# A change to a kernel

A Trainium2 kernel in raw Bass for eight cores. Each change is traced through the code before it is run; then its result is given, and at the end why.

## The inputs

From the reference program:

~~~python
D_MODEL = 1024
BATCH = 8
SEQ = 2048
DEPTH = 2
PLE_DIM = 256
HEAD_DIM = 64
N_HEADS_A = 8
N_HEADS_B = 8
N_KV_B = 2
DILATED_PATTERNS = ((128, 1), (512, 4), (2048, 16))
WINDOW_B = 128
NUM_BUCKETS = 32
MAX_DISTANCE = 1024
D_FF = ((8 * D_MODEL + 3 * 256 - 1) // (3 * 256)) * 256
RMS_EPS = 1e-6
NEG_INF = -1e30
WIDTH_A = N_HEADS_A * HEAD_DIM
WIDTH_BQ = N_HEADS_B * HEAD_DIM
WIDTH_BKV = N_KV_B * HEAD_DIM
IN_SPLITS = (WIDTH_A, WIDTH_A, WIDTH_A, WIDTH_BQ, WIDTH_BKV, WIDTH_BKV, D_MODEL, D_MODEL)
D_IN = sum(IN_SPLITS)
kernel_name = "hybrid_dilated_window_gqa_encoder"
def setup_inputs(seed: int = 0) -> dict:
    key = jax.random.key(seed)
    ks = jax.random.split(key, 24)
    f32 = jnp.float32
    def nrm(k_, shape, scale):
        return jax.random.normal(k_, shape, f32) * scale
    def gain(k_, shape):
        return 1.0 + 0.05 * jax.random.normal(k_, shape, f32)
    return {
        "x": nrm(ks[0], (BATCH, SEQ, D_MODEL), 1.0),
        "p": nrm(ks[1], (DEPTH, BATCH, SEQ, PLE_DIM), 1.0),
        "rel_table": nrm(ks[2], (NUM_BUCKETS, N_HEADS_A + N_HEADS_B), 0.1),
        "norm_mix_g": gain(ks[3], (DEPTH, D_MODEL)),
        "w_in": nrm(ks[4], (DEPTH, D_MODEL, D_IN), D_MODEL ** -0.5),
        "qnorm_a_g": gain(ks[5], (DEPTH, HEAD_DIM)),
        "knorm_a_g": gain(ks[6], (DEPTH, HEAD_DIM)),
        "qnorm_b_g": gain(ks[7], (DEPTH, HEAD_DIM)),
        "knorm_b_g": gain(ks[8], (DEPTH, HEAD_DIM)),
        "sink_b": nrm(ks[9], (DEPTH, N_HEADS_B), 0.5),
        "w_branch_a": nrm(ks[10], (DEPTH, WIDTH_A, D_MODEL), WIDTH_A ** -0.5),
        "w_branch_b": nrm(ks[11], (DEPTH, WIDTH_BQ, D_MODEL), WIDTH_BQ ** -0.5),
        "w_out": nrm(ks[12], (DEPTH, D_MODEL, D_MODEL), D_MODEL ** -0.5),
        "norm_ffn_g": gain(ks[13], (DEPTH, D_MODEL)),
        "w_ffn_gate": nrm(ks[14], (DEPTH, D_MODEL, D_FF), D_MODEL ** -0.5),
        "w_ffn_up": nrm(ks[15], (DEPTH, D_MODEL, D_FF), D_MODEL ** -0.5),
        "w_ffn_down": nrm(ks[16], (DEPTH, D_FF, D_MODEL), D_FF ** -0.5),
        "norm_ple_g": gain(ks[17], (DEPTH, D_MODEL)),
        "w_ple_gate": nrm(ks[18], (DEPTH, D_MODEL, D_MODEL), D_MODEL ** -0.5),
        "w_ple_proj": nrm(ks[19], (DEPTH, PLE_DIM, D_MODEL), PLE_DIM ** -0.5),
    }
~~~

## The kernel

This version passes the check below. Parts that the changes do not touch are left out, as marked.

~~~python
import numpy as np
import collections
from contextlib import ExitStack
import concourse.bass as bass
import concourse.mybir as mybir
from concourse.bass_utils import run_bass_kernel_spmd
F32 = mybir.dt.float32
BF16 = mybir.dt.bfloat16
AF = mybir.ActivationFunctionType
ALU = mybir.AluOpType
T = 2048
D = 1024
NCH = 8
TC = 512
NTC = 4
DFF = 2816
EPS = 1e-6
NEG = -30000.0
NVL = 36
STRIPS = [(1, 64, 64, 256), (4, 64, 64, 256), (16, 64, 0, 128), (1, 128, 128, 384)]
SBASE = [0, 256, 512, 640]
PER = [384, 384, 256, 512]
FBASE = [0, 3072, 6144, 8192]
EW = 1024
def _t5_bucket_np(rel):
    rel = np.asarray(rel, dtype=np.int64)
    half_b, max_exact = 16, 8
    sign = np.where(rel > 0, half_b, 0)
    n = np.abs(rel)
    nf = np.maximum(n, 1).astype(np.float32)
    large = max_exact + (np.log(nf / np.float32(max_exact)) / np.float32(np.log(1024 / max_exact))
                         * np.float32(half_b - max_exact)).astype(np.int32)
    large = np.minimum(large, half_b - 1)
    return sign + np.where(n < max_exact, n, large)
def _emat():
    E = np.zeros((33, len(STRIPS), 512), np.float32)
    for si, (d, half, c0, width) in enumerate(STRIPS):
        m = np.arange(512)
        rel = m - (width - 1 - c0)
        code = np.where(np.abs(rel) <= half, _t5_bucket_np(rel * d), 32)
        E[code, si, m] = 1.0
    return E.reshape(33, len(STRIPS) * 512)
def _cst():
    c = np.zeros((128, 256), np.float32)
    c[:, 0:128] = 1.0
    c[0:64, 128:192] = 1.0
    c[64:128, 192:256] = 1.0
    return c
def build(n_layers=2):
    nc = bass.Bass("TRN2", target_bir_lowering=False, dynamic_dma_scratch_size=4096)
    def din(name, shape):
        return nc.dram_tensor(name, list(shape), F32, kind="ExternalInput").ap()
# ... lines 53 to 67 left out
    y_d = nc.dram_tensor("y", [D, T], F32, kind="ExternalOutput").ap()
    f_t = nc.dram_tensor("fscr", [1, 12288], BF16, kind="Internal")
    xs_d = nc.dram_tensor("xscr", [D, T], F32, kind="Internal").ap()
    vs_t = nc.dram_tensor("vscr", [2, T, 256], BF16, kind="Internal")
    vs_d = vs_t.ap()
    with ExitStack() as stack:
        def sb(name, shape, dt):
            return stack.enter_context(nc.sbuf_tensor(name, list(shape), dt))
        X = sb("X", [128, NTC, NCH, TC], F32)
# ... lines 77 to 79 left out
        G = sb("G", [128, 22784], BF16)
        YP = sb("YP", [128, 11264], BF16)
# ... lines 82 to 88 left out
        psb = [stack.enter_context(nc.psum_tensor(f"ps{i}", [128, 512], F32)) for i in range(8)]
        ones_b = cst_b[:, 0:128]
        bones_b = cst_b[:, 128:256]
        sem = {}
        def make(*names):
            for name in names:
                sem[name] = stack.enter_context(nc.semaphore("s_" + name))
# ... lines 96 to 113 left out
        total = collections.Counter()
        def tick(name, by=1):
            total[name] += by
            return (name, total[name])
        def at(tok):
            return sem[tok[0]], tok[1]
        def ap(base, off, dims):
            return bass.AP(base.tensor, base.offset + off, [base.ap[0]] + [list(d) for d in dims])
        def Gv(off_bytes, nbytes, dt):
            a = G[:, off_bytes // 2:(off_bytes + nbytes) // 2]
            return a if dt == BF16 else a.bitcast(dt)
        def Xb(n, off_bytes, nbytes, dt):
            a = X[:, n].rearrange("p c t -> p (c t)")[:, off_bytes // 4:(off_bytes + nbytes) // 4]
            return a if dt == F32 else a.bitcast(dt)
        def xc(c, n):
            return X[:, n, c, :]
        def hc(c, n):
            return hT[:, c, n * TC:(n + 1) * TC]
        def kp(src):
            return src.rearrange("(k p) n -> p k n", p=128)
        def W3(s, k, n, off=0):
            return ring[s][:, off:off + k * n].rearrange("p (k n) -> p k n", k=k)
# ... lines 136 to 138 left out
        acc = [Xb(2, u * 8192, 8192, F32) for u in range(2)]
        ob = [Xb(2, i * 2048, 2048, F32) for i in range(8)]
        qbT = Xb(3, 0, 16384, BF16).rearrange("p (n c t) -> p n c t", n=4, c=4)
        vt = Gv(0, 27136, BF16).rearrange("p (t f) -> p t f", f=256)
        kb = [Gv(27136 + u * 4096, 4096, BF16) for u in range(2)]
        vb = Gv(35328, 6144, BF16).rearrange("p (t f) -> p t f", f=192)
        Dn = [Gv(41472 + i * 2048, 2048, F32) for i in range(2)]
        mg = Gv(0, 16384, BF16).rearrange("p (c t) -> p c t", c=8)
        vx = Gv(16384, 8192, BF16).rearrange("p (k n) -> p k n", k=8)
        hid = Gv(0, 45056, BF16).rearrange("p (n f t) -> p n f t", n=4, f=11)
        ppT = Gv(0, 8192, BF16).rearrange("p (c t) -> p c t", c=2)
        WPP = Gv(11264, 4096, BF16).rearrange("p (k n) -> p k n", k=2)
        Emat = Gv(27136, 8192, F32)
        Fsb = Gv(35328, 4096, BF16)
        yaT = YP[:, 0:8192].rearrange("p (c t) -> p c t", c=4)
        P = [YP[:, 8192 + i * 512:8192 + (i + 1) * 512] for i in range(6)]
        Erev = [YP[:, 0:3072], YP[:, 3072:6144], YP[:, 6144:8192], Gv(27136, 8192, BF16)]
        WD = YP[:, 0:11264].rearrange("p (k n) -> p k n", k=11)
        U0, U1, ALLP = slice(0, 64), slice(64, 128), slice(0, 128)
        x_v = x_d.rearrange("(c p) t -> p c t", p=128)
        xs_v = xs_d.rearrange("(c p) t -> p c t", p=128)
        y_v = y_d.rearrange("(c p) t -> p c t", p=128)
        def qb_blk(rows, b):
            return qbT[rows, b // 4, :, (b % 4) * 128:(b % 4 + 1) * 128]
        def wab_parts(W, l, i):
            out = [(W[:, 0:4, :], kp(w_a_d[l])[:, :, i * 512:(i + 1) * 512])]
            for u in range(2):
                out.append((W[u * 64:(u + 1) * 64, 4:8, :],
                            w_b_d[l][u * 256:(u + 1) * 256, i * 512:(i + 1) * 512].rearrange("(c e) n -> e c n", e=64)))
            return out
        def weight_parts(key, s):
# ... lines 170 to 176 left out
            if kind == "A2":
                W = W3(s, 8, 512)
# ... lines 179 to 181 left out
            if kind == "QB":
                W = ring[s][:, 0:4096].rearrange("p (k c u e) -> p k c u e", k=8, c=4, u=2)
# ... lines 184 to 192 left out
            if kind == "GU":
                cb, w = key[3], key[4]
                W = ring[s][:, 0:16 * w].rearrange("p (w k n) -> p w k n", w=2, k=8)
# ... lines 196 to 198 left out
        GU = ((0, 256), (256, 256), (512, 256), (768, 256), (1024, 256), (1280, 128))
# ... lines 200 to 208 left out
        def put(kind, **kw):
            it = dict(kind=kind, **kw)
            plan.append(it)
            return it
        turn = collections.Counter()
        def rot(name, opts):
            i = turn[name]
            turn[name] += 1
            return opts[i % len(opts)]
        fills = collections.Counter()
        def bank8():
            return rot("bank8", range(8))
        def take(b, sums=False):
            fills[b] += 1
            f = fills[b]
            return dict(b=b, gate=(f"free{b}", f - 1) if f > 1 else None, full=None if sums else tick(f"full{b}"), free=(f"free{b}", f))
        scr_gate = [None] * 4
        sq_gate = [None] * 4
        den_gate = [None] * 2
        slot_of, w_at, w_gate = {}, {}, [None] * 3
        seq_pos = [0]
        def wissue(s, gate=None):
            if seq_pos[0] >= len(seq):
                return
            key = seq[seq_pos[0]]
            seq_pos[0] += 1
            slot_of[key] = s
            parts = weight_parts(key, s)
            put("wload", s=s, parts=parts, gate=gate)
            w_at[key] = tick(f"w{s}", 16 * len(parts))
        def wdone(key):
            s = slot_of.pop(key)
            wissue(s, w_gate[s])
# ... lines 242 to 244 left out
        def h_tok(k, n):
            return ("hn", h_at[n] + k + 1)
        class Fill:
            def __init__(self):
                self.q = collections.deque()
                self.credit = 0.0
            def add(self, items):
                self.q.extend(items)
            def run(self, budget):
                self.credit += budget
                while self.q and self.credit >= self.q[0][0] * 0.5:
                    c, fn = self.q.popleft()
                    self.credit -= c
                    fn()
                if not self.q:
                    self.credit = 0.0
            def drain(self):
                while self.q:
                    self.q.popleft()[1]()
                self.credit = 0.0
        squares = [None] * NTC
        def norm_a(n, pair=True):
            squares[n] = put("nsq", n=n, pair=pair, x=x_at[n], h=h_gate[n], sq=[tick("nsq"), tick("nsq")], sum=tick("npair") if pair else None)
        def norm_b(l, gcol, n, pair=True):
            ri = rot("scr", range(4))
            src = squares[n]
            h_at[n] = total["hn"]
            tick("hn", 8)
            put("norm", n=n, col=l * NVL + gcol, c0=4 if pair else 0, ready=src["sum"] if pair else src["sq"][1],
                bank=take(bank8()), ri=ri, gate=scr_gate[ri], rs=tick("rs"), hn=h_at[n])
            scr_gate[ri] = ("hn", h_at[n] + 8)
        def qk_unit(l, key, wcol, width, n, gcol, dst, banks, stat, ready):
            u = dict(l=l, n=n, gcol=l * NVL + gcol, dst=dst)
            def mm(k):
                def f():
                    if k == 0:
                        u["bank"] = take(banks())
                    s = slot_of[key]
                    put("mm", bank=u["bank"], k=k, lhsT=W3(s, 8, width)[:, k, wcol:wcol + 128], rhs=hc(k, n), h=h_tok(k, n), w=w_at[key])
                    if k == 7:
                        h_gate[n] = w_gate[s] = u["bank"]["full"]
                        si = rot("sq", range(4))
                        u["si"], u["sq"] = si, tick("usq")
                        put("usq", u=u, gate=sq_gate[si])
                return f
            def fin():
                ri = rot("scr", range(4))
                u["ri"], u["gate"], u["rs"], u["stat"], u["ready"] = ri, scr_gate[ri], tick("rs"), take(stat()), ready()
                sq_gate[u["si"]] = u["stat"]["full"]
                scr_gate[ri] = u["bank"]["free"]
                u["done"] = u["bank"]["free"]
                put("ufin", u=u)
            return [(0.216, mm(k)) for k in range(8)], (0.216, fin), u
# ... lines 298 to 314 left out
        def q_unit(l, key, wcol, width, c, n, banks, stat):
            b = c % 2
            dst = [(ALLP, qv_[b][:, n * 512:(n + 1) * 512].rearrange("p (r s) -> p r s", r=16), True)]
            out = qk_unit(l, key, wcol, width, n, 24, dst, banks, stat, lambda: region_at[b])
            pair_units[l][c].append(out[2])
            return out
        def k_unit(l, key, wcol, width, c, n, banks, stat):
            b = c % 2
            dst = [(rows, kbuf[b][u][rows, 256 + n * 512:256 + (n + 1) * 512], False) for u, rows in ((0, U0), (1, U1))]
            out = qk_unit(l, key, wcol, width, n, 25, dst, banks, stat, lambda: region_at[b])
            pair_units[l][c].append(out[2])
            return out
        def qb_unit(l, cc, n, banks, stat):
            out = qk_unit(l, ("QB", l), cc * 128, 512, n, 26, [(ALLP, qbT[:, n, cc, :], False)], banks, stat, lambda: region_at[3])
            qb_units[l][n].append(out[2])
            return out
        def kb_unit(l, n, banks, stat):
            out = qk_unit(l, ("KVB", l), 0, 256, n, 27, [(U0, kb[0][U0, n * 512:(n + 1) * 512], False),
                                                        (U1, kb[1][U1, n * 512:(n + 1) * 512], False)], banks, stat, lambda: None)
            kb_units[l].append(out[2])
            return out
# ... lines 336 to 343 left out
            def mm(i, k):
                def f():
                    if i == 0 and k == 0:
                        st["bank"] = take(banks())
                    s = slot_of[key]
                    t = 2 * tp + i
                    put("vmm", bank=st["bank"], i=i, k=k, w=w_at[key], h=h_tok(k, t // 4), end=(k == 7 and i == 1),
                        out=psb[st["bank"]["b"]][:, i * 256:(i + 1) * 256], lhsT=hT[:, k, t * 128:(t + 1) * 128], rhs=W3(s, 8, 512)[:, k, 256:512])
                    if k == 7 and i == 1:
                        h_gate[t // 4] = w_gate[s] = st["bank"]["full"]
                return f
            def fin():
                vi = rot("vst", range(4))
                put("vfin", bank=st["bank"], vi=vi, vh=vh, tp=tp, gate=vst_at[vi], place=region_at[vi // 2])
                vst_at[vi] = tick(f"vst{vi}", 16)
                vs_at[vh][vi] = vst_at[vi]
# ... lines 360 to 362 left out
            def mm(i, k):
                def f():
                    if i == 0 and k == 0:
                        st["bank"] = take(banks())
                    s = slot_of[("KVB", l)]
                    t = 4 * tq + i
                    put("vmm", bank=st["bank"], i=i, k=k, w=w_at[("KVB", l)], h=h_tok(k, tq), end=(k == 7 and i == 3),
                        out=psb[st["bank"]["b"]][:, i * 128:(i + 1) * 128], lhsT=hT[:, k, t * 128:(t + 1) * 128], rhs=W3(s, 8, 256)[:, k, 128:256])
                    if k == 7 and i == 3:
                        h_gate[tq] = w_gate[s] = st["bank"]["full"]
                return f
            def fin():
                put("vbfin", bank=st["bank"], tq=tq)
                vb_done[l][tq] = st["bank"]["free"]
            return [(0.056, mm(i, k)) for i in range(4) for k in range(8)], (0.0, fin)
        vt_at = {}
        def vt_loads(c, part, gate, clr):
            vh, co = divmod(c, 2)
            loads = []
            def go(name, dst, off, dims):
                loads.append((name, dst, bass.AP(vs_t, vh * T * 256 + co * 128 + off, [list(d) for d in dims] + [[1, 128]])))
                vt_at[name] = tick(name, 16)
# ... lines 385 to 400 left out
        def late_add(delay, fn):
            late.append((now[0] + delay, fn))
        def late_flush():
            while late:
                late.popleft()[1]()
        SB, OB = (0, 1), (2, 3)
# ... lines 407 to 436 left out
        def e_rep(h, off, width, rep):
            return Ebuf[:, h, off:off + width].unsqueeze(1).broadcast_to([128, rep, width])
        def pair_steps(l, c, fin_hook):
# ... lines 440 to 443 left out
            def vcol(u):
                return slice(128, 256) if u == 0 else slice(0, 128)
            def same(b):
                return b[:, :]
            for u in range(2):
                h = 2 * c + u
                for r0 in range(0, 16, 4):
# ... lines 451 to 458 left out
                    def post(g, u=u, r0=r0):
                        if u == 0 and r0 == 0:
                            late_flush()
                        put("sum3", g=g, u=u, r0=r0, place=region_at[2], y=("ya", total["ya"]) if total["ya"] else None)
                        acc_at[u] = g["bank"]["free"]
                        if u == 1 and r0 == 12:
                            fin_hook("p3", g["sums"])
                    steps.append(dict(qk=qk, pv=pv, ev=(4, 128, e_rep(h, 512, 128, 4)), e=2, group={"post": post}, last=True))
            for Q in range(4):
                for u in range(2):
# ... lines 469 to 472 left out
                    def p1q(b):
                        return ap(qv, qo + 8 * b, [[32, 16], [1, 8]])
                    def p1q2(b):
                        return ap(qv, qo + 8 * b, [[8, 2], [32, 16], [1, 8]])
                    def p1o(b):
                        return lambda bk, b=b: ap(bk, 8 * b, [[32, 16], [1, 8]])
                    def p1o2(b):
                        return lambda bk, b=b: ap(bk, 8 * b, [[8, 2], [32, 16], [1, 8]])
                    def k1(j):
                        return ap(kbuf[buf][u], 256 + 128 * j - 64, [[1, 128]])
                    def vn(j):
                        return [f"vt1{j // 4}"]
# ... lines 485 to 505 left out
                    def post(g, u=u, Q=Q):
                        put("sum12", g=g, u=u, Q=Q, acc=acc_at[u])
                        if u == 0:
                            dq[Q] = dict(di=rot("D", range(2)))
                            dq[Q]["gate"] = den_gate[dq[Q]["di"]]
                        d = dq[Q]
                        d[u] = g["bank"]["free"]
                        def logs():
                            d["l", u] = tick("denl")
                            put("denl", src=acc[u][U1 if u == 0 else U0, Q * 512:(Q + 1) * 512], d=d, u=u, sums=d[u])
                        late_add(3, logs)
                        if u == 1:
                            def inv():
                                d["e"] = tick("dene")
                                put("dene", d=d)
                            def fin():
                                d["y"] = tick("ya")
                                den_gate[d["di"]] = d["y"]
                                put("yafin", d=d, c=c, Q=Q)
                            late_add(4, inv)
                            late_add(6, fin)
                            fin_hook(Q, g["sums"])
                    g["post"] = post
            return steps
        def b_steps(l, sk_tok, fill_of, pre_of, batch_of):
            steps = []
            pend = []
            def fin(b, oi):
                d = dict(di=rot("D", range(2)))
                d["gate"] = den_gate[d["di"]]
                d["y"] = tick("yb")
                den_gate[d["di"]] = d["y"]
                out = []
                for u in range(2):
                    def logs(u=u):
                        d["l", u] = tick("denl")
                        put("denl", src=ob[oi[u][0]][U1 if u == 0 else U0, :], d=d, u=u, sums=oi[u][1])
                    out.append(logs)
                def inv():
                    d["e"] = tick("dene")
                    put("dene", d=d)
                out.append(inv)
                out.append(lambda: put("ybfin", d=d, b=b, oi=[oi[0][0], oi[1][0]]))
                yb_at[l].append(d["y"])
                return out
            for b in range(16):
                oi = {}
                for u in range(2):
                    kts = [kt for kt in (b - 1, b, b + 1) if 0 <= kt < 16]
                    g = {}
                    def post(g, u=u, b=b, oi=oi):
                        i = rot("ob", range(8))
                        oi[u] = (i, g["bank"]["free"])
                        put("sumb", g=g, i=i, u=u, sk=sk_tok)
                        if u == 1:
                            if b < 8:
                                for dl, f in zip((2, 3, 4, 6), fin(b, oi)):
                                    late_add(dl, f)
                            else:
                                pend.append((b, oi))
                                if batch_of(b):
                                    for it in pend:
                                        for f in fin(*it):
                                            f()
                                    del pend[:]
                    g["post"] = post
                    for kt in kts:
                        sh = 128 * (1 - (kt - b))
                        ev = Ebuf[:, 4 * u:4 * u + 4, 640 + sh:640 + sh + 128]
                        st = dict(qk=[(kb[u][:, kt * 128:(kt + 1) * 128], qb_blk(slice(0, 128), b), 0, 512)],
                                  pv=[(vb[:, kt, 0:128] if u == 0 else vb[:, kt, 64:192], 0, 512, lambda bk: bk[:, :], [])],
                                  ev=(4, 128, ev), e=3, group=g, last=(kt == kts[-1]), b=b, kt=kt)
                        st["fill"] = fill_of(b)
                        if u == 0 and kt == kts[0]:
                            st["pre"] = lambda b=b: pre_of(b)
                        steps.append(st)
            return steps
# ... lines 583 to 587 left out
        def merge_units(l, h, banks):
            out = []
            for m in range(8):
                for n2 in range(2):
                    n = 2 * h + n2
                    st = {}
                    def mm(which, k, m=m, n2=n2, n=n, st=st):
                        def f():
# ... lines 596 to 598 left out
                            if which in ("Ga", "Gb"):
                                s = slot_of[("G", l, h, m // 2)]
                                W = ring[s][:, 0:4096].rearrange("p (w k n) -> p w k n", w=2, k=8)
# ... lines 602 to 612 left out
                            else:
                                s = slot_of[("WA", l, h)]
                                W, w = W3(s, 8, 512), w_at[("WA", l, h)]
                            rhs = yaT[:, k, n * 512:(n + 1) * 512] if which == "A" else qbT[:, n, k, :]
                            put("bmm", bank=bank, k=k, lhsT=W[:, kk, (m % 4) * 128:(m % 4 + 1) * 128], rhs=rhs, w=w,
                                y=ya_at[l][n] if which == "A" else yb_at[l][4 * n + 3])
# ... lines 619 to 628 left out
                            qb_gate[0] = bank["full"]
                            done = tick("mgd")
                            put("mgb", bank=bank, ra=st["ra"], rb=st["rb"], t=st["Gb"]["free"], m=m, n2=n2)
                            mg_at[n2] = done
                            scr_gate[st["ra"]] = scr_gate[st["rb"]] = done
                            if n2 == 1:
                                if m % 2 == 1:
# ... lines 636 to 645 left out
        def load_vx(l, gate):
            parts = wab_parts(vx, l, 0)
            put("vxload", parts=parts, gate=gate)
            vx_at[0] = tick("vx", 16 * len(parts))
# ... lines 650 to 677 left out
        def run_all(units):
            for _, f in units:
                f()
        def load_x(src, n, gates, halves=(0, 1)):
            put("xload", src=src, n=n, halves=halves, gates=gates)
            new = [tick(f"xl{n}{hh}", 16) for hh in halves]
            x_at[n] = tuple(new) if len(new) == 2 else (new[0], x_at[n][1]) if halves == (0,) else (x_at[n][0], new[0])
        def store_x(dst, n):
            put("xstore", dst=dst, n=n, x=x_at[n])
            return tuple(tick(f"xst{n}{hh}", 16) for hh in range(2))
# ... lines 688 to 695 left out
        def clear_x(n, l):
            put("clrx", n=n, h=("hn", h_at[n] + 8), stores=region_at[n])
            clr_x[l][n] = tick("clr", 4)
        def clear_vt(gate, l):
            put("clrvt", gate=gate)
            clr_vt[l] = tick("clr", 6)
        def clear_kb(gates, l):
            put("clrkb", gates=gates)
            clr_kb[l] = tick("clr", 3)
        def flips(which):
            it = put("flip", which=which)
            it["act"] = tick("flipa", 1 if which == 2 else 2) if which in (0, 2) else None
            it["dve"] = tick("flipv", 2 if which == 0 else 1) if which in (0, 3) else None
            return it
        for l in range(n_layers):
            last_layer = l == n_layers - 1
            def upfront(n, l):
                run_all(weave([q_unit(l, ("A", l, 0), 0, 512, 0, n, bank8, bank8), k_unit(l, ("A", l, 0), 128, 512, 0, n, bank8, bank8),
                               v_unit(l, ("A", l, 0), 0, 2 * n, bank8), v_unit(l, ("A", l, 0), 0, 2 * n + 1, bank8)]))
# ... lines 715 to 762 left out
                def hook(part, gate, c=c):
                    if c < 3:
                        vt_loads(c + 1, part, gate, clr_vt[l])
# ... lines 766 to 772 left out
                def pre(c=c):
                    fill.drain()
                    fill.add(segs[c])
# ... lines 776 to 793 left out
            def pre_of(b):
                if b == 0:
                    fill.add(rest)
                if b == 7:
                    fill.drain()
            def batch_of(b):
                return b < 8 or b in (11, 15)
            def fill_of(b):
                return q_rest if b < 8 else q_merge
# ... lines 803 to 806 left out
            def start_merge(old=bs[first8].get("pre")):
                if old:
                    old()
                late_flush()
                fill.add(merge0)
# ... lines 812 to 846 left out
            def down(n, fb):
                for m2 in range(NCH):
                    bank = take(bank8())
                    put("down", bank=bank, n=n, m2=m2, y=hid_at[n], w=wd_at[0], x=x_at[n][m2 // 4])
                    if m2 == 3:
                        x_new[n] = bank["free"]
                x_at[n] = (x_new[n], bank["free"])
                return bank["full"]
# ... lines 855 to 940 left out
        def once():
            seen = collections.Counter()
            def new(tok):
                if tok is None or seen[tok[0]] >= tok[1]:
                    return False
                seen[tok[0]] = tok[1]
                return True
            return new
        def tensor(e):
# ... lines 950 to 957 left out
            for it in plan:
# ... lines 959 to 998 left out
                elif kind == "front":
                    st = it["st"]
                    if "pair" in st:
                        l_, c_ = st["pair"]
                        if new(pair_units[l_][c_][-1]["done"]):
                            e.wait_ge(*at(pair_units[l_][c_][-1]["done"]))
                        if new(clr_x[l_][c_ % 2]):
                            e.wait_ge(*at(clr_x[l_][c_ % 2]))
                    else:
                        l_ = st["branch_b"]
                        for u in (kb_units[l_][st["kt"] // 4], qb_units[l_][st["b"] // 4][-1]):
                            if new(u["done"]):
                                e.wait_ge(*at(u["done"]))
                        if new(clr_kb[l_]):
                            e.wait_ge(*at(clr_kb[l_]))
# ... lines 1014 to 1108 left out
        def flip_views(si_, dims, off, oo):
            width_ = STRIPS[si_][3]
            nel = 1
            for _, ct_ in dims:
                nel *= ct_
            src = ap(Erev[si_], width_ - 1 - off, [[PER[si_], 8]] + [[-a_, b_] for a_, b_ in dims])
            dst = Ebuf[:, :, SBASE[si_] + oo:SBASE[si_] + oo + nel]
            if len(dims) == 2:
                dst = dst.rearrange("p h (a b) -> p h a b", a=dims[0][1])
            return dst, src
        def scalar(e):
# ... lines 1120 to 1126 left out
            for it in plan:
# ... lines 1128 to 1171 left out
                elif kind == "denl":
# ... lines 1173 to 1175 left out
                    if new(it["sums"]):
                        e.wait_ge(*at(it["sums"]))
                    e.activation(out=Dn[d["di"]][U0 if it["u"] == 0 else U1, :], in_=it["src"], func=AF.Ln).then_inc(sem["denl"], 1)
                elif kind == "dene":
                    d = it["d"]
                    e.wait_ge(*at(d["l", 1]))
                    e.activation(out=Dn[d["di"]], in_=Dn[d["di"]], func=AF.Exp, scale=-1.0).then_inc(sem["dene"], 1)
                elif kind == "tanh":
                    bank = it["bank"]
# ... lines 1185 to 1214 left out
        def vector(e):
# ... lines 1216 to 1226 left out
            for it in plan:
# ... lines 1228 to 1233 left out
                elif kind == "norm":
# ... lines 1235 to 1237 left out
                    for c in range(NCH):
                        e.scalar_tensor_tensor(out=hc(c, n), in0=xc(c, n), scalar=vd[:, it["col"] + c:it["col"] + c + 1], in1=scr[ri][:, :],
                                               op0=ALU.mult, op1=ALU.mult).then_inc(sem["hn"], 1)
                elif kind == "ufin":
                    u = it["u"]
# ... lines 1243 to 1245 left out
                    if new(u["rs"]):
                        e.wait_ge(*at(u["rs"]))
                    for rows, out, tr in u["dst"]:
                        i0, i1 = psb[u["bank"]["b"]][rows, :], scr[u["ri"]][rows, :]
                        if tr:
                            i0 = i0.rearrange("p (s r) -> p r s", r=16)
                            i1 = i1.rearrange("p (s r) -> p r s", r=16)
                        op = e.scalar_tensor_tensor(out=out, in0=i0, scalar=vd[rows, u["gcol"]:u["gcol"] + 1], in1=i1, op0=ALU.mult, op1=ALU.mult)
                    op.then_inc(sem[u["bank"]["free"][0]], 1)
                elif kind == "vfin":
# ... lines 1256 to 1270 left out
                elif kind == "front":
# ... lines 1272 to 1278 left out
                    e.wait_ge(*at(st["bank"]["free"]))
                    e.tensor_tensor(out=pv, in0=pv, in1=ev, op=ALU.mult).then_inc(sem["pm"], 1)
                elif kind == "sum3":
                    g, r0 = it["g"], it["r0"]
# ... lines 1283 to 1285 left out
                        if new(tok):
                            e.wait_ge(*at(tok))
                    e.wait_ge(*at(g["sums"]))
                    e.tensor_copy(out=ap(acc[it["u"]], r0 * 32, [[32, 4], [512, 4], [1, 32]]),
                                  in_=psb[g["bank"]["b"]][:, :].rearrange("p (a q s) -> p a q s", a=4, q=4)).then_inc(sem[g["bank"]["free"][0]], 1)
                elif kind == "sum12":
                    g, u = it["g"], it["u"]
                    sl = slice(it["Q"] * 512, (it["Q"] + 1) * 512)
                    if new(it["acc"]):
                        e.wait_ge(*at(it["acc"]))
                    e.wait_ge(*at(g["sums"]))
                    e.tensor_tensor(out=acc[u][:, sl], in0=psb[g["bank"]["b"]][:, :], in1=acc[u][:, sl], op=ALU.add).then_inc(sem[g["bank"]["free"][0]], 1)
                elif kind == "yafin":
                    d, c = it["d"], it["c"]
                    sl = slice(it["Q"] * 512, (it["Q"] + 1) * 512)
                    e.wait_ge(*at(d["e"]))
                    for u, rows in ((0, U0), (1, U1)):
                        op = e.tensor_tensor(out=yaT[rows, c, sl].rearrange("p (s r) -> p s r", r=16),
                                             in0=acc[u][rows, sl].rearrange("p (r s) -> p s r", r=16),
                                             in1=Dn[d["di"]][rows, :].rearrange("p (r s) -> p s r", r=16), op=ALU.mult)
                    op.then_inc(sem["ya"], 1)
                elif kind == "sinks":
                    vb0 = it["l"] * NVL
                    if it["l"] == 0:
                        e.memset(skf[:, :], 0.0).then_inc(sem["skd"], 1)
                        e.wait_ge(sem["seta"], n_layers)
                        e.wait_ge(sem["skd"], 1)
                    e.tensor_copy(out=skf[U1, 0:4], in_=vd[U1, vb0 + 28:vb0 + 32]).then_inc(sem["skd"], 1)
                    e.tensor_copy(out=skf[U0, 4:8], in_=vd[U0, vb0 + 32:vb0 + 36]).then_inc(sem["skd"], 1)
                elif kind == "sumb":
                    g, u = it["g"], it["u"]
                    if new(it["sk"]):
                        e.wait_ge(*at(it["sk"]))
                    e.wait_ge(*at(g["sums"]))
                    sk = skf[:, 4 * u:4 * u + 4].unsqueeze(2).broadcast_to([128, 4, 128])
                    e.tensor_tensor(out=ob[it["i"]].rearrange("p (c t) -> p c t", c=4), in0=psb[g["bank"]["b"]][:, :].rearrange("p (c t) -> p c t", c=4),
                                    in1=sk, op=ALU.add).then_inc(sem[g["bank"]["free"][0]], 1)
                elif kind == "ybfin":
                    d, b = it["d"], it["b"]
                    e.wait_ge(*at(d["e"]))
                    for u, rows in ((0, U0), (1, U1)):
                        op = e.tensor_tensor(out=qb_blk(rows, b), in0=ob[it["oi"][u]][rows, :].rearrange("p (c t) -> p c t", c=4),
                                             in1=Dn[d["di"]][rows, :].rearrange("p (c t) -> p c t", c=4), op=ALU.mult)
                    op.then_inc(sem["yb"], 1)
                elif kind == "mga":
                    bank, ri = it["bank"], it["ri"]
                    if new(it["t"]):
                        e.wait_ge(*at(it["t"]))
                    e.wait_ge(*at(bank["full"]))
                    e.scalar_tensor_tensor(out=scr[ri][:, :], in0=scr[ri][:, :], scalar=1.0, in1=psb[bank["b"]][:, :], op0=ALU.add,
                                           op1=ALU.mult).then_inc(sem[bank["free"][0]], 1)
                elif kind == "mgb":
                    bank, ra, rb = it["bank"], it["ra"], it["rb"]
                    if new(it["t"]):
                        e.wait_ge(*at(it["t"]))
                    e.wait_ge(*at(bank["full"]))
                    e.scalar_tensor_tensor(out=scr[rb][:, :], in0=scr[rb][:, :], scalar=1.0, in1=psb[bank["b"]][:, :], op0=ALU.add,
                                           op1=ALU.mult).then_inc(sem[bank["free"][0]], 1)
                    e.wait_ge(*at(bank["free"]))
                    e.tensor_tensor(out=mg[:, it["m"], it["n2"] * 512:(it["n2"] + 1) * 512], in0=scr[ra][:, :], in1=scr[rb][:, :],
                                    op=ALU.add).then_inc(sem["mgd"], 1)
                elif kind == "oadd":
# ... lines 1348 to 1350 left out
                    e.wait_ge(*at(bank["full"]))
                    e.scalar_tensor_tensor(out=xc(m2, n), in0=psb[bank["b"]][:, :], scalar=0.5, in1=xc(m2, n), op0=ALU.mult,
                                           op1=ALU.add).then_inc(sem[bank["free"][0]], 1)
                elif kind == "gu":
                    for n in it["ns"]:
# ... lines 1356 to 1358 left out
                        e.tensor_tensor(out=hid[:, n, it["fi"], :], in0=psb[bank["b"]][:, :], in1=scr[it["ris"][n]][:, :],
                                        op=ALU.mult).then_inc(sem[bank["free"][0]], 1)
                elif kind == "down":
                    bank, m2, n = it["bank"], it["m2"], it["n"]
# ... lines 1363 to 1366 left out
                elif kind == "ple":
                    bG, bP, n, m2, ri = it["bG"], it["bP"], it["n"], it["m2"], it["ri"]
                    e.wait_ge(*at(bP["full"]))
                    e.wait_ge(*at(bG["free"]))
                    e.tensor_tensor(out=scr[ri][:, :], in0=psb[bP["b"]][:, :], in1=scr[ri][:, :], op=ALU.mult).then_inc(sem[bP["free"][0]], 1)
                    if new(it["x"]):
                        e.wait_ge(*at(it["x"]))
# ... lines 1374 to 1376 left out
                    if it["which"] == 0:
                        e.wait_ge(sem["c_e0"], 16)
                        for hf in range(2):
                            dst, src = flip_views(0, [(1, 16), (16, 8)], 128 * hf, 128 * hf)
                            e.tensor_copy(out=dst, in_=src).then_inc(sem["flipv"], 1)
                    if it["which"] == 3:
                        e.wait_ge(sem["c_e3"], 16)
                        dst, src = flip_views(3, [(1, 384)], 0, 0)
                        e.tensor_copy(out=dst, in_=src).then_inc(sem["flipv"], 1)
        def pool(e):
            new = once()
            done = [0]
            def after():
                done[0] += 1
                return done[0] - 1
            e.dma_start(out=cst_b[:], in_=cst_d[:]).then_inc(sem["c_cst"], 16)
            for it in plan:
                kind = it["kind"]
                if kind == "wload":
                    if new(it["gate"]):
                        e.wait_ge(*at(it["gate"]))
                    for dst, src in it["parts"]:
                        e.dma_start(out=dst, in_=src).then_inc(sem[f"w{it['s']}"], 16)
                elif kind == "vxload":
                    if new(it["gate"]):
                        e.wait_ge(*at(it["gate"]))
                    for dst, src in it["parts"]:
                        e.dma_start(out=dst, in_=src).then_inc(sem["vx"], 16)
                elif kind == "wdload":
                    if new(it["gate"]):
                        e.wait_ge(*at(it["gate"]))
                    for qd in range(2):
                        e.dma_start(out=WD[:, :, qd * 512:(qd + 1) * 512], in_=it["src"][:, :, qd * 512:(qd + 1) * 512]).then_inc(sem["wd"], 16)
                elif kind == "pload":
                    if new(it["gate"]):
                        e.wait_ge(*at(it["gate"]))
                    e.dma_start(out=WPP[:, :, :], in_=kp(w_pp_d[it["l"]])).then_inc(sem["wpp"], 16)
                    e.dma_start(out=ppT[:, :, :], in_=p_d[it["l"]].rearrange("(c p) t -> p c t", p=128)).then_inc(sem["pp"], 16)
                elif kind == "clrx":
                    n = it["n"]
                    e.wait_ge(*at(it["h"]))
                    for tok in it["stores"] or ():
                        if new(tok):
                            e.wait_ge(*at(tok))
                    for u, z in ((0, U1), (1, U0)):
                        if after():
                            e.wait_ge(sem["clr"], done[0] - 1)
                        e.memset(kbuf[n][u][z, :], 0.0).then_inc(sem["clr"], 1)
                        v = U0 if u == 0 else U1
                        after()
                        e.wait_ge(sem["clr"], done[0] - 1)
                        e.memset(kbuf[n][u].rearrange("p (a t) -> p a t", a=10)[v, 0:10:9, :], 0.0).then_inc(sem["clr"], 1)
                elif kind == "clrvt":
                    if new(it["gate"]):
                        e.wait_ge(*at(it["gate"]))
                    for f0 in (0, 192):
                        if after():
                            e.wait_ge(sem["clr"], done[0] - 1)
                        e.memset(vt[:, :, f0:f0 + 64], 1.0).then_inc(sem["clr"], 1)
                    for sl, t0, t1 in ((U0, 0, 1), (U1, 16, 17), (U0, 17, 21), (U1, 33, 37)):
                        after()
                        e.wait_ge(sem["clr"], done[0] - 1)
                        e.memset(vt[sl, t0:t1, :], 0.0).then_inc(sem["clr"], 1)
                elif kind == "clrkb":
                    for tok in it["gates"]:
                        if new(tok):
                            e.wait_ge(*at(tok))
                    for dst, val in ((kb[0][U1, :], 0.0), (kb[1][U0, :], 0.0), (vb[:, :, 64:128], 1.0)):
                        after()
                        e.wait_ge(sem["clr"], done[0] - 1)
                        e.memset(dst, val).then_inc(sem["clr"], 1)
        def sync(e):
            new = once()
            e.dma_start(out=Emat[0:33, :], in_=emat_d[:]).then_inc(sem["c_emat"], 16)
            e.dma_start(out=tabf[0:32, :], in_=tab_d[:]).then_inc(sem["c_tab"], 16)
            e.dma_start(out=vecs[:], in_=vecs_d[:]).then_inc(sem["c_vecs"], 16)
            for n in range(NTC):
# ... lines 1454 to 1468 left out
            for it in plan:
# ... lines 1470 to 1475 left out
                elif kind == "vtl":
# ... lines 1477 to 1479 left out
                    if new(it["gate"]):
                        e.wait_ge(*at(it["gate"]))
                    if new(it["clr"]):
                        e.wait_ge(*at(it["clr"]))
                    for name, dst, src in it["loads"]:
                        e.dma_start(out=dst, in_=src).then_inc(sem[name], 16)
# ... lines 1486 to 1498 left out
            for n in range(NTC):
                for hh in range(2):
                    e.wait_ge(sem[f"xst{n}{hh}"], total[f"xst{n}{hh}"])
        with nc.Block() as block:
            block.tensor(tensor)
# ... lines 1504 to 1508 left out
def _pack_vecs(inp):
    v = np.zeros((128, 2 * NVL), np.float32)
    for l in range(2):
# ... lines 1512 to 1515 left out
        v[:, b + 24] = np.tile(np.asarray(inp["qnorm_a_g"][l]), 2)
        v[:, b + 25] = np.tile(np.asarray(inp["knorm_a_g"][l]), 2)
        v[:, b + 26] = np.tile(np.asarray(inp["qnorm_b_g"][l]), 2)
        v[:, b + 27] = np.tile(np.asarray(inp["knorm_b_g"][l]), 2)
        v[:, b + 28:b + 36] = np.broadcast_to(np.asarray(inp["sink_b"][l])[None, :], (128, 8))
    return v
_NC_CACHE = {}
# ... lines 1523 to 1538 left out
def kernel(**inputs):
    if "nc" not in _NC_CACHE:
        _NC_CACHE["nc"] = build(2)
    nc = _NC_CACHE["nc"]
    in_maps = make_in_maps(inputs, 8)
    res = run_bass_kernel_spmd(nc, in_maps, core_ids=list(range(8)))
    out = np.stack([np.asarray(r["y"], dtype=np.float32).T for r in res.results], axis=0)
    return out
~~~

## The check

Each version is built for the chip and then run in the instruction-level simulator with its race detector on. The run must end, and the outputs must be finite and agree with the reference within bounds. A version can fail by a data race, a semaphore race, a deadlock, NaN or inf, wrong values, a read of memory that it has not written, or a refusal by the build. The simulator fills memory that was never written with NaN and refuses most reads of bytes that still belong to an earlier tile. The race detector takes semaphore waits and drains, with what follows from them, as order. Queue order serves between TensorE's matmuls and transposes, except in the row-tile case below; on another engine it does not order a compute instruction's write after an earlier compute instruction's read, whatever the distance. It also counts as data races, when nothing orders them, two engines on one PSUM bank and 32-partition quadrant, reads included; two matmuls from different row tiles of one tiling mode into one bank and quadrant; and two Pool instructions in which different Q7 cores both read or both write the same 16 partitions, the cores being counted from each operand's start partition. A wait on an engine's compute instruction covers its earlier compute instructions. Most reads of SBUF or PSUM bytes last written under another tensor's name are refused, padding included.

## Change 1, to the kernel above

~~~diff
--- before.py
+++ after.py
@@ -225,6 +225,7 @@
         scr_gate = [None] * 4
         sq_gate = [None] * 4
         den_gate = [None] * 2
+        ob_gate = [None] * 8
         slot_of, w_at, w_gate = {}, {}, [None] * 3
         seq_pos = [0]
         def wissue(s, gate=None):
@@ -535,6 +536,7 @@
                 d["gate"] = den_gate[d["di"]]
                 d["y"] = tick("yb")
                 den_gate[d["di"]] = d["y"]
+                ob_gate[oi[0][0]] = ob_gate[oi[1][0]] = d["y"]
                 out = []
                 for u in range(2):
                     def logs(u=u):
@@ -556,7 +558,7 @@
                     def post(g, u=u, b=b, oi=oi):
                         i = rot("ob", range(8))
                         oi[u] = (i, g["bank"]["free"])
-                        put("sumb", g=g, i=i, u=u, sk=sk_tok)
+                        put("sumb", g=g, i=i, u=u, sk=sk_tok, y=ob_gate[i])
                         if u == 1:
                             if b < 8:
                                 for dl, f in zip((2, 3, 4, 6), fin(b, oi)):
@@ -1295,15 +1297,6 @@
                         e.wait_ge(*at(it["acc"]))
                     e.wait_ge(*at(g["sums"]))
                     e.tensor_tensor(out=acc[u][:, sl], in0=psb[g["bank"]["b"]][:, :], in1=acc[u][:, sl], op=ALU.add).then_inc(sem[g["bank"]["free"][0]], 1)
-                elif kind == "yafin":
-                    d, c = it["d"], it["c"]
-                    sl = slice(it["Q"] * 512, (it["Q"] + 1) * 512)
-                    e.wait_ge(*at(d["e"]))
-                    for u, rows in ((0, U0), (1, U1)):
-                        op = e.tensor_tensor(out=yaT[rows, c, sl].rearrange("p (s r) -> p s r", r=16),
-                                             in0=acc[u][rows, sl].rearrange("p (r s) -> p s r", r=16),
-                                             in1=Dn[d["di"]][rows, :].rearrange("p (r s) -> p s r", r=16), op=ALU.mult)
-                    op.then_inc(sem["ya"], 1)
                 elif kind == "sinks":
                     vb0 = it["l"] * NVL
                     if it["l"] == 0:
@@ -1316,17 +1309,12 @@
                     g, u = it["g"], it["u"]
                     if new(it["sk"]):
                         e.wait_ge(*at(it["sk"]))
+                    if new(it["y"]):
+                        e.wait_ge(*at(it["y"]))
                     e.wait_ge(*at(g["sums"]))
                     sk = skf[:, 4 * u:4 * u + 4].unsqueeze(2).broadcast_to([128, 4, 128])
                     e.tensor_tensor(out=ob[it["i"]].rearrange("p (c t) -> p c t", c=4), in0=psb[g["bank"]["b"]][:, :].rearrange("p (c t) -> p c t", c=4),
                                     in1=sk, op=ALU.add).then_inc(sem[g["bank"]["free"][0]], 1)
-                elif kind == "ybfin":
-                    d, b = it["d"], it["b"]
-                    e.wait_ge(*at(d["e"]))
-                    for u, rows in ((0, U0), (1, U1)):
-                        op = e.tensor_tensor(out=qb_blk(rows, b), in0=ob[it["oi"][u]][rows, :].rearrange("p (c t) -> p c t", c=4),
-                                             in1=Dn[d["di"]][rows, :].rearrange("p (c t) -> p c t", c=4), op=ALU.mult)
-                    op.then_inc(sem["yb"], 1)
                 elif kind == "mga":
                     bank, ri = it["bank"], it["ri"]
                     if new(it["t"]):
@@ -1386,6 +1374,7 @@
         def pool(e):
             new = once()
             done = [0]
+            marked = collections.Counter()
             def after():
                 done[0] += 1
                 return done[0] - 1
@@ -1402,6 +1391,28 @@
                         e.wait_ge(*at(it["gate"]))
                     for dst, src in it["parts"]:
                         e.dma_start(out=dst, in_=src).then_inc(sem["vx"], 16)
+                elif kind == "yafin":
+                    d, c = it["d"], it["c"]
+                    sl = slice(it["Q"] * 512, (it["Q"] + 1) * 512)
+                    if new(("clr", done[0])):
+                        e.wait_ge(sem["clr"], done[0])
+                    e.wait_ge(*at(d["e"]))
+                    for u, rows in ((0, U0), (1, U1)):
+                        op = e.tensor_tensor(out=yaT[rows, c, sl].rearrange("p (s r) -> p r s", r=16),
+                                             in0=acc[u][rows, sl].rearrange("p (r s) -> p r s", r=16),
+                                             in1=Dn[d["di"]][rows, :].rearrange("p (r s) -> p r s", r=16), op=ALU.mult)
+                    op.then_inc(sem["ya"], 1)
+                    marked["ya"] += 1
+                elif kind == "ybfin":
+                    d, b = it["d"], it["b"]
+                    if new(("clr", done[0])):
+                        e.wait_ge(sem["clr"], done[0])
+                    e.wait_ge(*at(d["e"]))
+                    for u, rows in ((0, U0), (1, U1)):
+                        op = e.tensor_tensor(out=qb_blk(rows, b), in0=ob[it["oi"][u]][rows, :].rearrange("p (c t) -> p c t", c=4),
+                                             in1=Dn[d["di"]][rows, :].rearrange("p (c t) -> p c t", c=4), op=ALU.mult)
+                    op.then_inc(sem["yb"], 1)
+                    marked["yb"] += 1
                 elif kind == "wdload":
                     if new(it["gate"]):
                         e.wait_ge(*at(it["gate"]))
@@ -1413,6 +1424,9 @@
                     e.dma_start(out=WPP[:, :, :], in_=kp(w_pp_d[it["l"]])).then_inc(sem["wpp"], 16)
                     e.dma_start(out=ppT[:, :, :], in_=p_d[it["l"]].rearrange("(c p) t -> p c t", p=128)).then_inc(sem["pp"], 16)
                 elif kind == "clrx":
+                    for name in ("ya", "yb"):
+                        if marked[name]:
+                            e.wait_ge(sem[name], marked[name])
                     n = it["n"]
                     e.wait_ge(*at(it["h"]))
                     for tok in it["stores"] or ():
@@ -1427,6 +1441,9 @@
                         e.wait_ge(sem["clr"], done[0] - 1)
                         e.memset(kbuf[n][u].rearrange("p (a t) -> p a t", a=10)[v, 0:10:9, :], 0.0).then_inc(sem["clr"], 1)
                 elif kind == "clrvt":
+                    for name in ("ya", "yb"):
+                        if marked[name]:
+                            e.wait_ge(sem[name], marked[name])
                     if new(it["gate"]):
                         e.wait_ge(*at(it["gate"]))
                     for f0 in (0, 192):
@@ -1438,6 +1455,9 @@
                         e.wait_ge(sem["clr"], done[0] - 1)
                         e.memset(vt[sl, t0:t1, :], 0.0).then_inc(sem["clr"], 1)
                 elif kind == "clrkb":
+                    for name in ("ya", "yb"):
+                        if marked[name]:
+                            e.wait_ge(sem[name], marked[name])
                     for tok in it["gates"]:
                         if new(tok):
                             e.wait_ge(*at(tok))
~~~

### Trace

1. Hunks in order.
   - `ob_gate = [None] * 8` is new plan-time state, one entry per `ob` buffer.
   - `fin` in `b_steps` records `ob_gate[...] = d["y"]`, a "yb" token, for both `ob` buffers of a block.
   - The `sumb` item gains `y=ob_gate[i]`.
   - The `yafin` branch leaves `vector`. It reads `acc` and `Dn`, writes `yaT`, and increments `ya`.
   - The Vector `sumb` gains a wait on `it["y"]`.
   - The `ybfin` branch leaves `vector`. It reads `ob` and `Dn`, writes `qbT`, and increments `yb`.
   - `pool` gains the counter `marked`, both moved branches with a `clr` wait in front, and waits on `ya`/`yb` before `clrx`, `clrvt` and `clrkb`.

2. Legality on Pool. The operands are `acc`/`ob` (float32 in X), `Dn` (float32 in G), `yaT` (bf16 in YP) and `qbT` (bf16 in X). All are SBUF; no PSUM bank is touched. `tensor_tensor` with a multiply is an ordinary Pool operation. The input and output slices of each instruction start on the same partition, 0 or 64. Nothing here for the build to refuse.

3. Do the Q7 cores clash between Pool instructions? Counted from the start partition, a `U1` operand puts core 0 on partitions 64-79, while a 128-partition memset such as `vb[:, :, 64:128]` puts core 4 there. Two moved instructions among themselves agree: U0 gives cores 0-3 on 0-63 and U1 gives cores 0-3 on 64-127, every time. Memset then multiply: `e.wait_ge(sem["clr"], done[0])` covers every memset issued so far. With `done[0]` at 0, `new` returns False and there is nothing to wait for. Multiply then memset: `e.wait_ge(sem[name], marked[name])` precedes all three clear kinds. Both directions are closed.

4. Are the semaphore counts still right? `tick("ya")` is followed directly by `put("yafin")`, so Pool's n-th increment is token n. For `yb`, `fin` ticks in block order; the deferred `ybfin` items go out in the same order, and blocks from 8 on are emitted in place after `start_merge` flushes the late queue. All `ya`/`yb` increments printed now come from Pool alone. A wait on the U1 instruction covers the U0 one before it. No ambiguous wait appears.

5. Can the new `sumb` wait deadlock? Block b uses buffers 2b mod 8 and 2b+1 mod 8. Blocks 0-3 find `ob_gate` empty in layer 0. Block 4 gets buffer 0 with block 0's token; its `ybfin` is queued 6 steps after block 0's end, long before. Block 8 waits on block 4. Block 12 waits on block 8, whose `fin` ran in the batch at b = 11. Every producer is earlier in the plan, so no cycle follows.

6. Is `ob` reuse within branch B ordered? Block 4's `sumb` rewrites `ob[0]`, which block 0's `ybfin` read on Pool. The line `if new(it["y"]): e.wait_ge(*at(it["y"]))` orders it. Closed.

7. Who else reads those bytes? `acc = [Xb(2, u * 8192, 8192, F32) ...]` and `ob = [Xb(2, i * 2048, 2048, F32) ...]` are the same 16384 bytes of X[:, 2]. `ob[0..3]` are the four Q slices of `acc[0]`; `ob[4..7]` those of `acc[1]`. So the first `sumb` items overwrite what pair 3's `yafin` items read: `ob[2]` (block 1, u 0) lies on `acc[0]` Q=2, `ob[3]` (block 1, u 1) on `acc[0]` Q=3.

8. What makes `sumb` wait for those `yafin` reads? Its waits are `sk`, `y` and `g["sums"]`. For blocks 0-3 of layer 0, `y` is None; in layer 1 it is a `yb` token of layer 0. Neither speaks of pair 3's `ya`. That leaves `sums`, and whatever stands behind it.

9. While `yafin` ran on Vector, a later Vector product `.then_inc(sem["pm"], 1)` covered it, and the PV matmuls behind `sums` carry that order back to Vector. With `yafin` on Pool, `pm` no longer covers the read.

10. Does another chain do it? `denl` carries `d["gate"]` from `den_gate`, the `y` of two uses earlier (its wait falls in omitted `scalar` lines). Pair 3's Q=2 and Q=3 logs would thus follow `ya` of Q=0 and Q=1, which protects `ob[0]` and `ob[1]`. Block 0's log has Q=2's token; block 1's log has Q=3's. Yet block 1's logs are created inside the `post` of block 1, u 1, after that post has put the `sumb` writing `ob[3]`. So Q=3's token is asked for only after the write it would need to precede.

11. Could `clrkb` cover it, as branch-B fronts wait on `clr_kb`? It now waits on `marked["ya"]`, but only for `yafin` items already in the plan. Q=3's `fin` is `late_add(6, ...)` after the final pair step, and no printed `late_flush` stands between that and block 0; `pre_of` has none. Block 0 has 2 + 2 steps, so with delays counted in steps Q=3's `yafin` lands among block 1's steps, after the clear. `run_steps` is partly omitted, but an earlier flush would only put `yafin` on the Pool queue sooner; no Vector wait comes with it.

12. The sibling place: pair-to-pair reuse of `acc`. `sum3` carries `y=("ya", total["ya"])` after `late_flush()` at u 0, r0 0, and later posts of the pair follow. That wait now reaches Pool and stays correct. Only the pair-to-branch-B handover has no such token.

13. Remaining consumers. `bmm` waits on `ya_at` and `yb_at` before reading `yaT` and `qbT`. `yafin` writes over `Erev` bytes only after `dene`, which follows Scalar's flips in order and, through `sums` and `pm`, Vector's flip. `ybfin` overwrites `qbT` after the sums of both u, hence after its QK reads. These close.

14. Weighing. The clears, counts, `ob` rotation and `sum3` hold. What stays open is Pool's read of `acc[0][U0, 1536:2048]` in pair 3's last `yafin` against Vector's write of `ob[3]` in block 1: the same 2 KiB per partition on partitions 0-63, two engines, no printed wait between. Q=2 against `ob[2]` is a weaker second case. The forecast is a data race reported by the detector; values might well come out right by timing. The residual doubt is an order hidden in the omitted step runner.

Verdict before the run: it fails with a data race (chance of passing: 8 in 100).

### Result

The version failed with a data race.

~~~text
RaceCondition: Single-core race (core 0)
WRITE(X) without proper synchronization with prior op READ(X) which is Pool instruction #74, but this WRITE is only synchronized with Pool instructions through #73.
Prior Instruction I-22161 :  PL TensorTensor out=[dt.bfloat16@YP_set+7680:[[11264, 64], [1, 16], [16, 32]]] in=[dt.float32@X_set+9728:[[16384, 64], [1, 512]], dt.float32@G_set+10880:[[11392, 64], [1, 512]]] op=AluOpType.mult 
Current Instruction I-18874 : DVE TensorTensor out=[dt.float32@X_set+9728:[[16384, 128], [1, 512]]] in=[dt.float32@ps3_set:[[512, 128], [1, 512]], dt.float32@skf_set+4:[[8, 128], [1, 4], [0, 128]]] op=AluOpType.add  update:S[s_free3]++1
~~~

## Trying a fix

Steps 8 to 11 found this. Pool #74 reads `X_set+9728`, `acc[0]` Q=3, in pair 3's `yafin`; I-18874 writes `ob[3]` there, ordered only through #73. `sumb` must wait for `ya`; its own wait spares every later `ob` writer too.

~~~diff
--- before.py
+++ after.py
@@ -559,5 +559,5 @@
                         i = rot("ob", range(8))
                         oi[u] = (i, g["bank"]["free"])
-                        put("sumb", g=g, i=i, u=u, sk=sk_tok, y=ob_gate[i])
+                        put("sumb", g=g, i=i, u=u, sk=sk_tok, y=ob_gate[i], ya=("ya", total["ya"]))
                         if u == 1:
                             if b < 8:
@@ -1310,4 +1310,6 @@
                     if new(it["sk"]):
                         e.wait_ge(*at(it["sk"]))
+                    if new(it["ya"]):
+                        e.wait_ge(*at(it["ya"]))
                     if new(it["y"]):
                         e.wait_ge(*at(it["y"]))
~~~

The passing kernel ran `yafin` before the overlapping `sumb` on Vector, so its tick and put already precede that `sumb` in the plan, and `total["ya"]` counts it. The wait names only earlier Pool items, so a deadlock is unlikely. The remaining risk is a second reader hidden by this stop: a left-out gate on the reload of X[:, 2] or on later G writers might have relied on Vector order. The merge matmuls' `yb` waits likely cover those. Chance of passing: 85 in 100.

The patched version passed the check.

The pass confirms that a `ya` wait in front of `sumb` cures the fault; the patched version was not run on a chip. The move to Pool stays whole. The wait is wider than the bytes need: the `sumb` that writes `ob[0]` waits for every `yafin` counted by then, not only for Q=0's. The passes do not show what gates the left-out reload of X[:, 2] has. The code printed shows no other place to mend.

## Why change 1 failed

The rule is that a write on one engine needs a wait that covers another engine's earlier read of the same bytes. The Trainium skill's page "Trainium Architecture — The Big Picture" says that the engines are independent processors and that unsynchronised concurrent access to the same memory is a real hazard, so a chip could multiply overwritten sums (not run). Before the change, a later `pm` increment on Vector covered `yafin` and came back through the PV matmuls and `sums`; the TensorE wait on `pm` is among the left-out lines.

The trace in hindsight. Steps 7 to 9 decided it and hold.

Step 11 guessed at left-out scheduling: where Q=3's `yafin` falls against the steps of branch B is settled by no printed line. Its "no Vector wait comes with it" is too wide: a `yafin` planned before `clrkb` would be ordered through `marked["ya"]`, `clr_kb` and the front. The race shows that this order did not occur.

Step 10 leaned on unprinted `scalar` waits. Step 14's second case, Q=2 against `ob[2]`, was not reported although that write comes earlier in Vector's queue; the patched version's wait covers it in any case.

To carry over. When an elementwise step moves from Vector to Pool, list every later write to the bytes it reads, and every later access to the bytes it writes, on any engine that relied on Vector's progress, aliases under other names included (here `acc` and `ob`). Find for each a wait that covers the moved step, directly or through a chain of waits, most simply one on its own semaphore.
